# A change to a kernel

A Trainium2 kernel in raw Bass. Each change is traced through the code before it is run; then its result is given, and at the end why.

## The inputs

From the reference program:

~~~python
D_MODEL = 1024
BATCH = 1
SEQ = 512
DEPTH = 1
CHUNK = 64
Q_BLOCK = 128
DA_HEADS = 4
DA_HEAD_DIM = 64
DA_WIDTH = DA_HEADS * 2 * DA_HEAD_DIM
SB_HEADS = 8
SB_HEAD_DIM = 64
SB_WIDTH = SB_HEADS * SB_HEAD_DIM
MIX_WIDTH = DA_WIDTH + SB_WIDTH
IN_WIDTH = 3 * DA_WIDTH + 3 * SB_WIDTH
REL_BUCKETS = 32
REL_MAX_DIST = 128
N_GROUPS = 4
EXPERTS_PER_GROUP = 8
N_EXPERTS = N_GROUPS * EXPERTS_PER_GROUP
TOP_K = 2
EXPERT_HIDDEN = 512
MOE_BLOCK = 256
EPS = 1e-6
CTX_LEN = 256
GRID_W = 64
FOURIER_GROUPS = 4
FOURIER_GROUP_DIM = 128
FOURIER_WIDTH = FOURIER_GROUPS * FOURIER_GROUP_DIM
MLA_HEADS = 8
QK_NOPE_DIM = 64
QK_ROPE_DIM = 32
V_HEAD_DIM = 64
Q_LORA_RANK = 256
KV_LORA_RANK = 128
MIX_WIDTH_2 = FOURIER_WIDTH + MLA_HEADS * V_HEAD_DIM
KV_COL = FOURIER_WIDTH + Q_LORA_RANK
IN_WIDTH_2 = FOURIER_WIDTH + Q_LORA_RANK + KV_LORA_RANK + QK_ROPE_DIM
D_FF = -(-8 * D_MODEL // (3 * 256)) * 256
ROPE_BASE = 10000.0
NORM_EPS = 1e-6
_drawn_inputs = setup_inputs
def setup_inputs(seed=0):
    out = dict(first_inputs(seed))
    for name, value in second_inputs(seed + 1).items():
        if name != "x":
            out[name + "_2"] = value
    return out
def setup_inputs(seed=0):
    import zlib
    import numpy as np
    out = dict(_drawn_inputs(seed))
    spreads = {}
    factors = {'qn_g': 2.677,
     'kn_g': 3.153,
     'lam_q1': 62.068,
     'sb_out_g': 2.824,
     'b_router_g': 53.608,
     'b_router_e': 6.544,
     'ctx_2': 3.155,
     'g_q_a_2': 8.0,
     'g_kv_a_2': 2.978,
     'lam_k2': 2.77,
     'subln_g': 4.071,
     'g_ffn': 2.86,
     'b_ada_2': 3.83,
     'g_post_mix_2': 4.877,
     'g_pre_ffn_2': 3.261,
     'g_post_ffn_2': 4.54}
    for name, (base, spread) in spreads.items():
        noise = np.random.default_rng([zlib.crc32(name.encode()), seed]).standard_normal(out[name].shape)
        drawn = base * np.exp(spread * noise) if base else spread * noise
        out[name] = __import__('jax').numpy.asarray(drawn.astype(out[name].dtype))
    for name, factor in factors.items():
        out[name] = (out[name] * factor).astype(out[name].dtype)
    return out
~~~

## The kernel

This version passes the check below. Parts that the changes do not touch are left out, as marked.

~~~python
from contextlib import ExitStack
import numpy as np
import concourse.bass as bass
from concourse import mybir
F32 = mybir.dt.float32
F32R = mybir.dt.float32r
SBUF_BYTES = 229376
I32 = mybir.dt.int32
ALU = mybir.AluOpType
ACT = mybir.ActivationFunctionType
AX = mybir.AxisListType.X
EPS = 1e-6
# ... lines 13 to 42 left out
def three(e, o, lh, ll, rh, rl, first, last):
    mm(e, o, lh, rh, first, False)
    mm(e, o, lh, rl, False, False)
    return mm(e, o, ll, rh, False, last)
# ... lines 47 to 50 left out
def body(nc, ctx, I, out):
# ... lines 52 to 75 left out
    P = [ps[:, b, :] for b in range(8)]
# ... lines 77 to 131 left out
    UH, UL = ([again(f"{n}{k}", [128, 1024], "ring", SLOT * 3 + 2048 * k + a) for k in range(2)] for n, a in (("UH", 0), ("UL", 1024)))
# ... lines 133 to 160 left out
    WO_BANKS = [[0, 1, 2, 3], [6, 7, 4, 5]]
# ... lines 162 to 234 left out
    WH = [again(f"WH{k}", [128, 2048], o, 0) for k, o in enumerate(("B1", "TO"))]
    WL = [again(f"WL{k}", [128, 2048], o, 2048) for k, o in enumerate(("B1", "TO"))]
# ... lines 237 to 265 left out
    where, before, landed = [], [], []
# ... lines 267 to 284 left out
        before.append(max([j for j in range(i) if where[j] == k], default=None))
# ... lines 286 to 289 left out
    def slot_at(i, lo, hi):
        k = where[i]
        return ring[:, k, lo:hi] if k < NSLOT else (B3[:, 0:4096], B3[:, 4096:8192], TO)[k - NSLOT][:, lo:hi]
# ... lines 293 to 316 left out
    da_s, da_max, da_exp, da_w, da_T, da_wt, da_o, od_out = (
        sem(n) for n in ("da_s", "da_max", "da_exp", "da_w", "da_T", "da_wt", "da_o", "od_out"))
# ... lines 319 to 321 left out
    sbn_act, sbn_mm, sbn_out, od_sq, od_rs, od_nrm, od_T, od_hi, od_lo, so_hi, so_lo = (
        sem(n) for n in ("sbn_act", "sbn_mm", "sbn_out", "od_sq", "od_rs", "od_nrm", "od_T", "od_hi", "od_lo", "so_hi", "so_lo"))
    wo_hi, wo_lo, wo_mm, x1 = (sem(n) for n in ("wo_hi", "wo_lo", "wo_mm", "x1"))
# ... lines 325 to 336 left out
    spent = x_in + [prm_in, cst_in, ohb_in, brow_out, tbr_in, zero_out, eps_set, x_rstd, x_sq, xs_act, xn_act, xn_dve, qg_set, brow_mm, brow_cp,
                    xT_mm, hT_hi, hT_lo, proj_hi, proj_lo, proj_mm, dn_act, dn_mm, dqk_out, dv_out, sq_out, sk_out, sv_out,
                    tb_set, lam_dot, lam_exp, lam_set, cs_exp, cs_set, da_s, da_max, da_exp, da_w, da_q, da_r, da_T, da_wt, da_o, od_out,
                    ada_mm, ada_row, ada_T, ada_mod, tri_set, sb_z, sb_log, sb_relu, sb_lsel, sb_split, sb_s, sb_exp,
                    sb_asel, sb_oT, sbn_act, sbn_mm, sbn_out, od_sq, od_rs, od_nrm, od_T, od_hi, od_lo, so_hi, so_lo, wo_hi, x1,
                    sb_o, wo_lo, wo_mm, h2_sq, h2_rs, h2_T, h2c_act, h2c_dve, lg_mm, lg_cp, lg_T]
# ... lines 343 to 359 left out
    def consumed(j):
# ... lines 361 to 364 left out
        if j < I_EXP:
            return wo_lo, 4 * (j - I_WO) + 4
# ... lines 367 to 398 left out
    def sync(e):
# ... lines 400 to 425 left out
        e.wait_ge(wo_mm, 32)
# ... lines 427 to 453 left out
        for k in range(4):
            for c, n in ((slice(0, 1024), 2),) if k < 3 else ((slice(0, 512), 2), (slice(512, 1024), 4)):
# ... lines 456 to 509 left out
    def tensor(e):
# ... lines 511 to 537 left out
        for n in range(16):
            kind, u = n // 4, n % 4
            hi, lo = UH[n % 2][:, :], UL[n % 2][:, :]
            if kind < 2:
                hi, lo = (w.rearrange("p (c n) -> p c n", c=8) for w in (hi, lo))
# ... lines 543 to 547 left out
                for c in range(8):
# ... lines 549 to 552 left out
                    m = three(e, P[SK_BANKS[u] if kind else n], hi[:, c, :], lo[:, c, :], HH[:, c, :], HL[:, c, :], c == 0, c == 7)
# ... lines 554 to 559 left out
            else:
                hi, lo = (w.rearrange("p (c n) -> p c n", c=2) for w in (hi, lo))
# ... lines 562 to 566 left out
                for k in range(4):
# ... lines 568 to 573 left out
                    for c in range(2):
                        q = slice(128 * k, 128 * k + 128)
                        m = three(e, P[k if kind == 2 else DV_BANKS[k]], HH[:, 2 * u + c, q], HL[:, 2 * u + c, q], hi[:, c, :], lo[:, c, :],
                                  u == 0 and c == 0, u == 3 and c == 1)
                m.then_inc(proj_mm, 1)
            if n in ADA_AT:
                ada_product(ADA_AT[n])
        def place(i, c):
            lo = 256 if c == 3 else 0
            return P[3 * (i % 2) + min(c, 2)][:, lo:lo + 512 - 128 * c]
        def below(i, o, tri, tri_r, d):
            n, k = 512 - 128 * d, i % 2
            if n >= 256:
                mm(e, o, tri_r, LH[k][:, off[d]:off[d] + n], False, True)
                return mm(e, o, tri_r, LL[k][:, off[d]:off[d] + n], False, True)
            return mm(e, o, tri, LP[k][:, off[d]:off[d] + n], False, True)
        def projection(j):
            n = 16 + j
            hi, lo = (w[n % 2][:, :].rearrange("p (c n) -> p c n", c=8) for w in (UH, UL))
            if j:
                e.wait_ge(dqk_out, j)
            e.wait_ge(proj_lo, n + 1)
            for c in range(8):
                m = three(e, P[6], hi[:, c, :], lo[:, c, :], HH[:, c, :], HL[:, c, :], c == 0, c == 7)
            m.then_inc(proj_mm, 1)
        def head_norm(j):
            if j >= 3 and j % 2:
                e.wait_ge(sb_oT, (j - 1) // 2)
            if j == 0:
                e.wait_ge(ada_mod, 11)
            e.wait_ge(dn_act, 3 * j + 1)
            mm(e, P[7], blk, NORM[0], True, True).then_inc(dn_mm, 1)
        e.wait_ge(sv_out, 4)
        for i in range(10):
            if i == 1:
                e.wait_ge(dv_out, 4)
            if i < 8:
                m, r = i // 2, slice(64 * (i % 2), 64 * (i % 2) + 64)
                for g in (2, 1, 0):
                    if i >= 2:
                        e.wait_ge(sb_exp, 3 * (i - 2) + 3 - g)
                    for c in blocks[g]:
                        t = mm(e, place(i, c), sk[r, m, 128 * c:128 * c + 128], sq[r, m, 128 * c:512], c < 3, True)
                    t.then_inc(sb_z, 1)
            if 1 <= i < 9:
                head_norm(i - 1)
                if i == 1:
                    e.wait_ge(tri_set, 1)
                for g in (2, 1, 0):
                    e.wait_ge(sb_split, 6 * (i - 1) + 2 * (3 - g))
                    for c in blocks[g]:
                        o = place(i - 1, c)
                        t = below(i - 1, o, ntri, ntr, c)
                        for d in range(c + 1, 4):
                            t = below(i - 1, o[:, 128 * (d - c):512 - 128 * c], none, nor, d)
                    t.then_inc(sb_s, 1)
            if i < 8:
                if i == 0:
                    e.wait_ge(dv_out, 4)
                projection(i)
            if i >= 3 and i % 2:
                m = (i - 3) // 2
                e.wait_ge(dn_act, 3 * min(i - 1, 7) + 2)
                if m:
                    e.wait_ge(sb_oT, m)
                e.wait_ge(sb_asel, 8 * m + 8)
                for c in range(4):
                    for j, x in enumerate((2 * m, 2 * m + 1)):
                        t = mm(e, P[7][64 * j:64 * j + 64, 128 * c:512], sv[:, c, 64 * x:64 * x + 64],
                               AE[x % 3][:, off[c]:off[c] + 512 - 128 * c], c == 0, c == 3)
                t.then_inc(sb_o, 1)
        def wo_norm(m):
            if m:
                e.wait_ge(sbn_act, 3 * m - 1)
            if m == 2:
                e.wait_ge(od_out, 1)
            e.wait_ge(sbn_act, 3 * m + 1)
            mm(e, P[6 + m // 2], blk, SSQ, True, True).then_inc(sbn_mm, 1)
        def turn_rows(n):
            if n:
                e.wait_ge(od_lo, n)
            else:
                e.wait_ge(ada_mod, 23)
            e.wait_ge(od_nrm, n + 1)
            qt = 3 - n
# ... lines 659 to 684 stand in the diff
            qt, h = DA[i]
            w, p = 128 * qt + 128, 2 * (i % 2)
            if i >= 2:
                e.wait_ge(da_max, 2 * (i - 2) + 2)
            for j in range(2):
                m = mm(e, P[p + j][:, 0:w], dq[64 * j:64 * j + 64, h, 128 * qt:128 * qt + 128], dk[64 * j:64 * j + 64, h, 0:w], True, True)
            m.then_inc(da_s, 1)
        for i in range(18):
            if i == 0:
                da_scores(0)
                da_scores(1)
            elif i == 1:
                da_scores(2)
            else:
                qt, h = DA[i - 2]
                b = 6 + qt % 2
                if i >= 3:
                    e.wait_ge(da_wt, i - 2)
                e.wait_ge(da_w, 2 * (i - 2) + 2)
                for c in range(qt + 1):
                    t = e.transpose(P[4][:, 128 * c:128 * c + 128], E[(i - 2) % 3][0][:, 128 * c:128 * c + 128], ident)
# ... lines 706 to 711 stand in the diff
                    e.wait_ge(sbn_act, 5)
                if h == 0 and qt < 2:
                    e.wait_ge(od_out, 2 - qt)
                if h == 0 and qt == 1:
                    e.wait_ge(sbn_act, 11)
                e.wait_ge(da_wt, i - 1)
                m = acc(e, P[b][:, 128 * h:128 * h + 128],
                        [(WT[i % 2][:, 128 * c:128 * c + 128], dv[:, c, 128 * h:128 * h + 128]) for c in range(qt + 1)])
                m.then_inc(da_o, 1)
            if i in ADA_DA:
                ada_product(ADA_DA[i])
            if i - 1 in ADA_DA:
# ... lines 724 to 736 stand in the diff
        for c in range(8):
            if c == 0:
                e.wait_ge(x1, 8)
            for k in range(4):
                t = e.transpose(P[c][:, 128 * k:128 * k + 128], X[:, k, 128 * c:128 * c + 128], ident)
            t.then_inc(h2_T, 1)
        for c in range(8):
            e.wait_ge((h2c_dve, h2c_act)[c % 2], c // 2 + 1)
            m = mm(e, P[0][64 * (c % 2):64 * (c % 2) + 64, :], WR[:, c, :], h2T[:, c, :], c < 2, c >= 6)
        m.then_inc(lg_mm, 1)
        e.wait_ge(lg_cp, 1)
        for k in range(4):
            t = e.transpose(P[1][:, 128 * k:128 * k + 128], LT[:, 128 * k:128 * k + 128], ident)
        t.then_inc(lg_T, 1)
        idle_products(7)
        e.wait_ge(ms_set, 1)
        mm(e, P[2][:, 0:32], stri, MS[:, 0, :], True, True)
        mm(e, P[2][:, 32:160], ones, MS[:, 0:1, :].to_broadcast([128, 4, 32]), True, True)
        mm(e, P[2][:, 32:128], stri, MS[:, 1:4, :], False, True)
        for q in range(1, 4):
            m = mm(e, P[2][:, 32 * q + 32:160], ones, MS[:, q:q + 1, :].to_broadcast([128, 4 - q, 32]), False, True)
        m.then_inc(rank_mm, 1)
        idle_products(4)
        def gather(p):
            k = p % 2
            e.wait_ge(oh_set, 3 * p + 3)
            if p == 0:
                e.wait_ge(h2n, 4)
            for n in range(2):
                if p:
                    e.wait_ge(ga_xt, 2 * p - 1 + n)
                for q in range(4):
                    c = 4 * n + q
                    m = acc(e, P[n][:, 128 * q:128 * q + 128], [(xn[:, i, 128 * c:128 * c + 128], OH[k][:, i, :]) for i in range(4)])
                m.then_inc(ga_mm, 1)
        def turn(x):
            if x:
                e.wait_ge(ht_cp, x)
            e.wait_ge(up_hg, x + 1)
            for f in range(4):
                t = e.transpose(P[4][:, 64 * f:64 * f + 64], HG[x % 2][:, 128 * f:128 * f + 128], ident[0:64, 0:64])
            t.then_inc(hg_T, 1)
        def ctx_cols(c):
            if c:
                e.wait_ge(cT_dve, c)
            else:
                e.wait_ge(cr_dve, 2)
            for d in range(2):
                for k in range(2):
                    t = e.transpose(P[5][:, 256 * d + 128 * k:256 * d + 128 * k + 128], crows[:, k, 128 * (c + d):128 * (c + d) + 128], ident)
            t.then_inc(cT_mm, 1)
        gather(0)
        for x in range(NE + 1):
            if x < NE:
                i = I_EXP + 3 * x
                w13, b = [slot_at(i + k, 0, 4096).rearrange("p (w c n) -> p w c n", w=2, c=4) for k in range(2)], 2 + x % 2
                if x % 2 == 0:
                    e.wait_ge(ga_xt, x + 2)
                if x >= 2:
                    e.wait_ge(up_hg, x - 1)
                e.wait_ge(slot_in[where[i]], landed[i])
                for c in range(8):
                    if c == 4 and x:
                        turn(x - 1)
                    if c == 4:
                        e.wait_ge(slot_in[where[i + 1]], landed[i + 1])
                    xt = XT[x // 2 % 2][:, c, 64 * (x % 2):64 * (x % 2) + 64]
                    mm(e, P[b][64:128, :], xt, w13[c // 4][:, 0, c % 4, :], c == 0, c == 7)
                    m = mm(e, P[b][0:64, :], xt, w13[c // 4][:, 1, c % 4, :], c == 0, c == 7)
                    if c == 3:
                        m.then_inc(up_half, 1)
                m.then_inc(up_mm, 1)
            else:
                turn(x - 1)
            if x in (25, 26):
                ctx_cols(4 * (x - 25))
            if x % 2 == 1 and x + 1 < NE:
                gather(x // 2 + 1)
            if x >= 1:
                y = x - 1
# ... lines 817 to 928 left out
        def channels(g, b, mid_b):
            r = slice(128 * g, 128 * g + 128)
# ... lines 931 to 1025 left out
        def gate_up(f, r, banks, chunk):
            wh, wl = (w[f % 2][:, :].rearrange("p (c n) -> p c n", c=16) for w in (WH, WL))
            e.wait_ge(ws_lo, f + 1)
            for g, b in ((0, banks[0]), (8, banks[1])):
                for c in range(8):
                    if g == 0:
                        chunk(c)
                    m = three(e, P[b][:, r], wh[:, g + c, :], wl[:, g + c, :], XH[:, c, r], XL[:, c, r], c == 0, c == 7)
                m.then_inc(gu_mm, 1)
        for k in range(4):
# ... lines 1036 to 1051 left out
            if k == 3:
                e.wait_ge(h3_dve, 2)
                e.wait_ge(h3_act, 2)
                gate_up(0, slice(0, 256), (0, 1), lambda c: e.wait_ge(h3_lo, c + 1))
# ... lines 1056 to 1058 left out
        gate_up(0, slice(256, 512), (0, 1), lambda c: e.wait_ge(h3_lo, 8 + c + 1))
        for f in range(1, 22):
# ... lines 1061 to 1068 left out
            gate_up(f, slice(0, 512), (b, b + 1), lambda c: None)
        def down(f, k, w, q):
# ... lines 1071 to 1073 left out
            for h in range(2):
                m = three(e, P[2 * k + h], XH[:, x, 128 * k:128 * k + 128], XL[:, x, 128 * k:128 * k + 128],
# ... lines 1076 to 1097 left out
    def scalar(e):
# ... lines 1099 to 1152 left out
        def logs(i, g):
            lo, hi = grp[g]
            d, n = LP[i % 2][:, lo:hi], 9 * i + 3 * (2 - g)
# ... lines 1156 to 1158 left out
            e.activation(d, P[3 * (i % 2) + g][:, 0:hi - lo], ACT.Abs).then_inc(sb_log, 1)
# ... lines 1160 to 1163 left out
        def exps(y, g):
            lo, hi = grp[g]
# ... lines 1166 to 1168 left out
            e.activation(AE[y % 3][:, lo:hi], P[3 * (y % 2) + g][:, 0:hi - lo], ACT.Exp).then_inc(sb_exp, 1)
# ... lines 1170 to 1181 left out
                if j:
                    e.wait_ge(dqk_out, j)
                e.wait_ge(dn_mm, j + 1)
                ln(NORM[1], P[7], 64).then_inc(dn_act, 1)
                e.wait_ge(dn_act, 3 * j + 2)
                rsqrt(NORM[1]).then_inc(dn_act, 1)
                exps(j, 2)
            for g in (1, 0):
                if i < 8:
                    logs(i, g)
                if j >= 0:
                    exps(j, g)
            if i < 7:
                proj_high(17 + i)
        def wo_high(n):
            h, u = WO[n]
            if n % 4 == 0:
                e.wait_ge(slot_in[where[I_WO + h]], landed[I_WO + h])
            if n < 2:
                e.wait_ge(proj_mm, 24)
            else:
                e.wait_ge(wo_mm, 4 * n - 4)
            e.activation(UH[n % 2][:, :].rearrange("p (c n) -> p c n", c=2), slot(I_WO + h, 8, 512)[:, 2 * u:2 * u + 2, :],
                         ACT.Copy).then_inc(wo_hi, 1)
        def so_norm(m):
            if m:
                e.wait_ge(sbn_out, m)
            else:
                e.wait_ge(dqk_out, 8)
            e.wait_ge(sbn_mm, m + 1)
            ln(LW[:, 0:512], P[6 + m // 2], 64).then_inc(sbn_act, 1)
            e.wait_ge(sbn_act, 3 * m + 2)
            rsqrt(LW[:, 0:512]).then_inc(sbn_act, 1)
        def so_square(m):
            if m:
                e.wait_ge(sbn_mm, m)
            e.wait_ge(sb_oT, m + 1)
            e.activation(SSQ, oT[:, m, :], ACT.Square).then_inc(sbn_act, 1)
        def so_high(m):
            e.wait_ge(sbn_out, m + 1)
            e.activation(OHS[:, m, :], oT[:, m, :], ACT.Copy).then_inc(so_hi, 1)
        def od_rms(n):
            r = slice(12 - 4 * n, 16 - 4 * n)
            e.wait_ge(od_sq, 4 * n + 4)
            ln(rso[:, r], sso[:, r], 128).then_inc(od_rs, 1)
            e.wait_ge(od_rs, 2 * n + 1)
            rsqrt(rso[:, r]).then_inc(od_rs, 1)
        def od_high(n):
            qt = 3 - n
            e.wait_ge(od_T, n + 1)
            e.activation(OHD[:, :, 128 * qt:128 * qt + 128], P[5].rearrange("p (m n) -> p m n", m=4), ACT.Identity, scale=slg).then_inc(od_hi, 1)
        e.wait_ge(lam_set, 3)
        e.wait_ge(sb_o, 4)
        for i in range(18):
            y = i - 2
            if y >= 0:
                qt, h = DA[y]
                w = 128 * qt + 128
                if y >= 2:
                    e.wait_ge(da_o, y - 1)
                e.wait_ge(da_T, y + 1)
                e.activation(WT[y % 2][:, 0:w], P[4][:, 0:w], ACT.Copy).then_inc(da_wt, 1)
            if i < 16:
                w, k = 128 * DA[i][0] + 128, i % 3
                e.wait_ge(da_max, 2 * i + 2)
                for j in range(2):
                    e.activation(E[k][j][:, 0:w], E[k][j][:, 0:w], ACT.Exp, bias=mx[:, 2 * k + j:2 * k + j + 1], scale=-1.0,
                                 accum_out=zz[:, k:k + 1] if j else Z0[:, i:i + 1]).then_inc(da_exp, 1)
            if y >= 0 and h == 3:
                e.wait_ge(da_o, y + 1)
                e.wait_ge(da_r, 4 - qt)
                for g in range(4):
                    r = slice(128 * g, 128 * g + 128)
                    a = e.activation(OD[:, qt, r], P[6 + qt % 2][:, r], ACT.Copy, scale=Z0[:, y - 3 + g:y - 2 + g])
                a.then_inc(od_out, 1)
            if i in (2, 4, 7, 9):
                so_norm((2, 4, 7, 9).index(i))
            if i in (0, 2, 4, 7):
                so_square((0, 2, 4, 7).index(i))
            if i in (4, 6, 9, 11):
# ... lines 1262 to 1269 stand in the diff
        od_rms(3)
        od_high(3)
        for n in range(2, 8):
            wo_high(n)
        e.wait_ge(mod_set, 6)
        for k in range(4):
            e.wait_ge(x1, 5 + k)
            e.activation(junk, X[:, k, :], ACT.Square, accum_out=ss[:, k:k + 1]).then_inc(h2_sq, 1)
            e.wait_ge(h2_sq, k + 1)
        ln(rs, ss, 1024).then_inc(h2_rs, 1)
        e.wait_ge(h2_rs, 1)
        rsqrt(rs).then_inc(h2_rs, 1)
        for c in range(1, 8, 2):
            e.wait_ge(h2_T, c + 1)
            e.activation(h2T[:, c, :], P[c], ACT.Identity, scale=g_ffn[:, c:c + 1]).then_inc(h2c_act, 1)
        e.wait_ge(h2_rs, 2)
        for k in range(4):
            e.activation(xn[:, k, :], X[:, k, :], ACT.Identity, scale=rs[:, k:k + 1]).then_inc(h2n, 1)
        e.wait_ge(eg_sub, 1)
        e.activation(eg, eg, ACT.Exp).then_inc(eg_exp, 1)
        e.wait_ge(e2_sub, 1)
        e.activation(e2, e2, ACT.Exp).then_inc(eg_exp, 1)
        e.wait_ge(si_set, 1)
        for x in range(NE + 1):
            if x == 24:
                ln_exp_table()
                e.wait_ge(ctx_in, 16)
                for k in range(2):
                    e.activation(TMP[:, 3072:4096], crows[:, k, :], ACT.Square, accum_out=sso[:, k:k + 1]).then_inc(cr_act, 1)
                    e.wait_ge(cr_act, k + 1)
                ln(rso[:, 0:2], sso[:, 0:2], 1024).then_inc(cr_act, 1)
                e.wait_ge(cr_act, 3)
                rsqrt(rso[:, 0:2]).then_inc(cr_act, 1)
            if x < NE:
                if x:
                    e.wait_ge(up_hg, x)
                e.wait_ge(up_mm, x + 1)
                e.activation(SL, P[2 + x % 2][64:128, :], ACT.Silu).then_inc(up_sl, 1)
            if x >= 1:
                y = x - 1
                if y >= 2:
                    e.wait_ge(y_out[y % 2], 32 * (y // 2))
                e.wait_ge(dn_mm2, y + 1)
                e.activation(YS[y % 2], P[6 + y % 2], ACT.Copy).then_inc(ys_cp, 1)
                e.wait_ge(ys_cp, y + 1)
                for h in range(2):
                    e.dma_start(ydram[CAP * y:CAP * y + CAP, 512 * h:512 * h + 512], YS[y % 2][64 * h:64 * h + 64, :]).then_inc(y_out[y % 2], 16)
        ln_exp_table()
        e.wait_ge(cleared, 1)
        e.wait_ge(cx_mm, 1)
        e.activation(LW[:, 0:256], P[0][:, 0:256], ACT.Square).then_inc(cx_act, 1)
        e.wait_ge(cx_mm, 3)
        ln(LW[:, 256:512], P[2][:, 0:256], 128).then_inc(cx_act, 1)
        e.wait_ge(cx_act, 2)
        rsqrt(LW[:, 256:512]).then_inc(cx_act, 1)
        for m in range(4):
            e.wait_ge(cx_mm, 5 + m)
            e.activation(KB[2 * m + 1][0:64, 0:256], P[3 + m][64:128, 0:256], ACT.Copy).then_inc(cx_act, 1)
        for k in range(2):
            e.wait_ge(y_out[k], NE * 16)
        e.wait_ge(cx_dve, 7)
        passes(act_pass)(e)
        def turned_rows(k):
            e.wait_ge(xo_T, 2 * k + 2)
            for c in range(4, 8):
                e.activation(hT[:, c, 128 * k:128 * k + 128], P[2 * k + 1][:, 128 * c - 512:128 * c - 384], ACT.Identity,
                             scale=Am[:, c, 0:1], bias=MOD[:, c, 0:1]).then_inc(hT_act, 1)
        ln_exp_table()
        e.wait_ge(ov_done, 1)
        for k in range(4):
            e.wait_ge(xo, 2 * k + 2)
            e.activation(jc, X[:, k, :], ACT.Square, accum_out=ss[:, k:k + 1]).then_inc(xo_act, 1)
            e.wait_ge(xo_act, 4 * k + 1)
            ln(rs[:, k:k + 1], ss[:, k:k + 1], 1024).then_inc(xo_act, 1)
            e.wait_ge(xo_act, 4 * k + 2)
            rsqrt(rs[:, k:k + 1]).then_inc(xo_act, 1)
            e.wait_ge(xo_act, 4 * k + 3)
            e.activation(DR[k], ident, ACT.Identity, scale=rs[:, k:k + 1]).then_inc(xo_act, 1)
            if k >= 2:
                turned_rows(k - 2)
# ... lines 1350 to 1459 left out
        def modulated_half(s):
            r = slice(256 * s, 256 * s + 256)
# ... lines 1462 to 1537 left out
    def vector(e):
# ... lines 1539 to 1554 left out
        def proj_low(n):
            w, u = slot(I_PROJ[n // 4], 8, 512), n % 4
            src = w[:, 2 * u:2 * u + 2, :] if n // 4 in (2, 3) else w[:, :, 128 * u:128 * u + 128]
            hi, lo = (x[n % 2][:, :].rearrange("p (c n) -> p c n", c=src.shape[1]) for x in (UH, UL))
            e.wait_ge(proj_hi, n + 1)
            minus(lo, src, hi).then_inc(proj_lo, 1)
# ... lines 1561 to 1610 left out
            e.tensor_copy(dv[:, k, :], P[DV_BANKS[k]]).then_inc(dv_out, 1)
        e.wait_ge(qg_set, 1)
        for i in range(10):
            for g in (2, 1, 0):
                if i < 8:
                    k, (lo, hi), (a, b) = i % 2, grp[g], split[g]
                    d, n = LP[k][:, lo:hi], 3 * i + 2 - g
                    e.wait_ge(sb_log, 3 * n + 3)
                    e.scalar_tensor_tensor(out=d, in0=P[3 * k + g][:, 0:hi - lo], scalar=0.0, in1=d, op0=ALU.max,
                                           op1=ALU.add).then_inc(sb_relu, 1)
                    e.wait_ge(sb_lsel, 4 * i + 4 - g)
                    e.tensor_copy(LH[k][:, a:b], LP[k][:, a:b]).then_inc(sb_split, 1)
                    e.wait_ge(sb_split, 2 * n + 1)
                    minus(LL[k][:, a:b], LP[k][:, a:b], LH[k][:, a:b]).then_inc(sb_split, 1)
                if g == 2 and 1 <= i <= 8:
                    j = i - 1
                    e.wait_ge(dn_act, 3 * j + 3)
                    times((dq, dk)[j // 4][:, j % 4, :], P[6], (qg, kg)[j // 4], NORM[1], ALU.mult).then_inc(dqk_out, 1)
            if i < 7:
                proj_low(17 + i)
            if i >= 3 and i % 2:
                m = (i - 3) // 2
                e.wait_ge(sb_o, m + 1)
                e.tensor_copy(oT[:, m, :], P[7]).then_inc(sb_oT, 1)
        def so_gain(m):
            e.wait_ge(sbn_act, 3 * m + 3)
            times(oT[:, m, :], oT[:, m, :], sbg, LW[:, 0:512], ALU.mult).then_inc(sbn_out, 1)
        def so_low(m):
            e.wait_ge(so_hi, m + 1)
            minus(OLS[:, m, :], oT[:, m, :], OHS[:, m, :]).then_inc(so_lo, 1)
        def od_squares(n):
            e.wait_ge(od_out, n + 1)
            for g in range(12 - 4 * n, 16 - 4 * n):
                q = 4 * n + g - (12 - 4 * n)
                if q:
                    e.wait_ge(od_sq, q)
                e.tensor_tensor_reduce(jk, odv[:, g, :], odv[:, g, :], 1.0, 0.0, ALU.mult, ALU.add, sso[:, g:g + 1]).then_inc(od_sq, 1)
        def od_normed(n):
            o = odv[:, 12 - 4 * n:16 - 4 * n, :]
            e.wait_ge(od_rs, 2 * n + 2)
            e.tensor_tensor(o, o, rso[:, 12 - 4 * n:16 - 4 * n].unsqueeze(2).to_broadcast([128, 4, 128]), ALU.mult).then_inc(od_nrm, 1)
        def od_low(n):
            q = slice(128 * (3 - n), 512 - 128 * n)
            e.wait_ge(od_hi, n + 1)
            times(OLD[:, :, q], P[5].rearrange("p (m n) -> p m n", m=4), slg, OHD[:, :, q], ALU.subtract).then_inc(od_lo, 1)
        def wo_low(n):
            h, u = WO[n]
            hi, lo = (x[n % 2][:, :].rearrange("p (c n) -> p c n", c=2) for x in (UH, UL))
            e.wait_ge(wo_hi, n + 1)
            minus(lo, slot(I_WO + h, 8, 512)[:, 2 * u:2 * u + 2, :], hi).then_inc(wo_lo, 1)
        e.wait_ge(tbr_in, 64)
        e.memset(TB[0:64, :, 0:64], -NEG).then_inc(tb_set, 1)
        e.wait_ge(tb_set, 1)
        for i in range(17):
            if i < 16:
                qt, h = DA[i]
                w, k, p = 128 * qt + 128, i % 3, 2 * (i % 2)
                if i >= 3:
                    e.wait_ge(da_T, i - 2)
                e.wait_ge(da_s, i + 1)
                for j in range(2):
                    e.tensor_tensor_reduce(E[k][j][:, 0:w], P[p + j][:, 0:w], TB[:, h, w - 1::-1], 1.0, 3e38,
                                           ALU.add, ALU.min, mx[:, 2 * k + j:2 * k + j + 1]).then_inc(da_max, 1)
            if i - 1 in ADA_DA:
                ada_rows(ADA_DA[i - 1])
            if i >= 1:
                y = i - 1
                w, k = 128 * DA[y][0] + 128, y % 3
                r1 = rz[:, k:k + 1]
                e.wait_ge(da_exp, 2 * y + 2)
                e.reciprocal(r1, zz[:, k:k + 1]).then_inc(da_q, 1)
                e.wait_ge(da_q, y + 1)
                times(r1, r1, nlam, Z0[:, y:y + 1], ALU.mult).then_inc(da_w, 1)
                e.wait_ge(da_w, 2 * y + 1)
                times(E[k][0][:, 0:w], E[k][1][:, 0:w], r1, E[k][0][:, 0:w], ALU.add).then_inc(da_w, 1)
                if y % 4 == 3:
                    e.reciprocal(Z0[:, y - 3:y + 1], Z0[:, y - 3:y + 1]).then_inc(da_r, 1)
            if i - 1 in ADA_DA:
                ada_cols(ADA_DA[i - 1])
            if i in (3, 5, 8, 10):
# ... lines 1691 to 1704 stand in the diff
        od_low(3)
        for n in range(2, 10):
            if n < 8:
                wo_low(n)
            if n == 2:
                e.wait_ge(ada_mod, 24)
                step = Steps(e, mod_set)
                step(e.tensor_scalar(Am, MOD[:, 8:16, :], 1.0, None, ALU.add))
                step(e.tensor_tensor(Am, Am, g_pre.unsqueeze(2).to_broadcast([128, 8, 2]), ALU.mult))
                step(e.tensor_scalar(Af, MOD[:, 32:40, 0], 1.0, None, ALU.add))
                step(e.tensor_tensor(Af, Af, g_pref, ALU.mult))
                step(e.tensor_tensor(GPm, MOD[:, 16:24, 0], g_post, ALU.mult))
                step(e.tensor_tensor(GPf, MOD[:, 40:48, 0], g_postf, ALU.mult))
            if n in (5, 9):
                h = n // 4 - 1
                for k in range(4):
                    xs = X[:, k, 512 * h:512 * h + 512]
                    e.wait_ge(wo_mm, 16 * h + 12 + k + 1)
                    e.tensor_tensor(xs, P[WO_BANKS[h][k]], xs, ALU.add).then_inc(x1, 1)
        for c in range(0, 8, 2):
            e.wait_ge(h2_T, c + 1)
            e.tensor_scalar(h2T[:, c, :], P[c], g_ffn[:, c:c + 1], None, ALU.mult).then_inc(h2c_dve, 1)
        e.wait_ge(lg_mm, 1)
        e.tensor_copy(LT, P[0]).then_inc(lg_cp, 1)
        step = Steps(e, rt_step)
        def tt(o, a, b, op):
            step(e.tensor_tensor(o, a, b, op))
        def red(o, a, op):
            step(e.tensor_reduce(o, a, AX, op))
        def first_max(l, n):
            top, eq, hot, ix = tmp(4), tmp(4, n), tmp(4, n), tmp(4)
            red(top, l, ALU.max)
            tt(eq, l, bc(top, n), ALU.is_equal)
            tt(eq, eq, mid(i99[:, 0:n], 4), ALU.mult)
            red(ix, eq, ALU.min)
            tt(hot, mid(i99[:, 0:n], 4), bc(ix, n), ALU.is_equal)
            return top, hot
        pl = P[1].rearrange("p (t n) -> p t n", t=4)
        e.wait_ge(h2_rs, 2)
        e.wait_ge(lg_T, 1)
        tt(L, pl[:, :, 0:36], bc(rs, 36), ALU.mult)
        tt(L2, pl[:, :, 64:100], bc(rs, 36), ALU.mult)
        tt(L, L, L2, ALU.add)
        tt(L, L, mid(brt, 4), ALU.add)
        gtop, goh = first_max(lg, 4)
        pick, l8, l8b = tmp(4, 8, 4), tmp(4, 8), tmp(4, 8)
        tt(pick, L[:, :, 4:36].rearrange("p t (g n) -> p t n g", g=4), goh.unsqueeze(2).to_broadcast([128, 4, 8, 4]), ALU.mult)
        red(l8, pick, ALU.add)
        top1, oh1 = first_max(l8, 8)
        step(e.scalar_tensor_tensor(out=l8b, in0=oh1, scalar=NEG, in1=l8, op0=ALU.mult, op1=ALU.add))
        top2, oh2 = first_max(l8b, 8)
        for j, hot in enumerate((oh1, oh2)):
            tt(MM[:, j].rearrange("p t (g n) -> p t g n", g=4), hot.unsqueeze(2).to_broadcast([128, 4, 4, 8]), bc(goh, 8), ALU.mult)
        e.tensor_tensor(MS, MM[:, 0], MM[:, 1], ALU.add).then_inc(ms_set, 1)
        ej, wk, rank, S0, cnt, cond = tmp(2, 4), tmp(2, 4, 32), tmp(2, 4), tmp(2, 4), tmp(32), tmp(2, 4)
        tt(wk, MM, each(iexp), ALU.mult)
        red(ej, wk, ALU.add)
        step(e.tensor_scalar(S0, ej, float(CAP), None, ALU.mult))
        e.wait_ge(rank_mm, 1)
        tt(wk, MM, P[2][:, 0:128].rearrange("p (t n) -> p t n", t=4).unsqueeze(1).to_broadcast([128, 2, 4, 32]), ALU.mult)
        step(e.tensor_copy(cnt, P[2][:, 128:160]))
        red(rank, wk, ALU.add)
        tt(S0, S0, rank, ALU.add)
        step(e.tensor_scalar(cond, rank, CAP - 0.5, 2.0 * NE * CAP, ALU.is_gt, ALU.mult))
        e.tensor_tensor(S0, S0, cond, ALU.add).then_inc(s0_set, 1)
        e.wait_ge(s0_set, 1)
        def one_hot(p):
            k = p % 2
            if p >= 2:
                e.wait_ge(ga_mm, 2 * p - 2)
            if p:
                e.wait_ge(oh_set, 3 * p)
            for j, dst in ((0, OH[k]), (1, OHX)):
                e.scalar_tensor_tensor(out=dst, in0=bc((S if p else S0)[:, j, :], 128), scalar=-128.0 * p, in1=mid(iota, 4),
                                       op0=ALU.add, op1=ALU.is_equal).then_inc(oh_set, 1)
            e.wait_ge(oh_set, 3 * p + 2)
            e.tensor_tensor(OH[k], OH[k], OHX, ALU.add).then_inc(oh_set, 1)
        def gathered(p):
            k = p % 2
            if p >= 2:
# ... lines 1785 to 1894 left out
        def turned(g, b):
# ... lines 1896 to 1898 left out
            for h in range(4):
                r = slice(32 * h, 32 * h + 32)
# ... lines 1901 to 1985 left out
        def ffn_low(n):
# ... lines 1987 to 1990 left out
            hi, lo = (w[n % 2][:, :].rearrange("p (c n) -> p c n", c=src.shape[1]) for w in (WH, WL))
            e.wait_ge(ws_hi, n + 1)
            minus(lo, src, hi).then_inc(ws_lo, 1)
        def modulated_half(s):
            r = slice(256 * s, 256 * s + 256)
# ... lines 1996 to 2012 left out
        for k in range(4):
# ... lines 2014 to 2020 left out
            gained(k, gpm, slice(0, 1024), gm_dve, 2 * k)
# ... lines 2022 to 2040 left out
        for k in range(4):
            e.wait_ge(gf_act, 3 * k + 3)
            for c, n in ((slice(0, 1024), 2 * k),) if k < 3 else ((slice(0, 512), 6), (slice(512, 1024), 8)):
# ... lines 2044 to 2156 left out
~~~

## The check

Each version is built for the chip and then run in the instruction-level simulator with its race detector on. The run must end, and the outputs must be finite and agree with the reference within bounds. A version can fail by a data race, a semaphore race, a deadlock, NaN or inf, wrong values, a read of memory that it has not written, or a refusal by the build. The simulator fills memory that was never written with NaN and refuses most reads of bytes that still belong to an earlier tile.

## Change 1, to the kernel above

~~~diff
--- before.py
+++ after.py
@@ -659,26 +659,26 @@
             for m in range(4):
                 t = e.transpose(P[5][:, 128 * m:128 * m + 128], OD[:, qt, 128 * m:128 * m + 128], ident)
             t.then_inc(od_T, 1)
-        def out_projection(n):
+        def out_part(n, k):
             h, u = WO[n]
             hi, lo = (w[n % 2][:, :].rearrange("p (c n) -> p c n", c=2) for w in (UH, UL))
             rh, rl = (OHD, OLD) if u < 2 else (OHS, OLS)
-            if n < 2:
-                e.wait_ge(so_lo, 2 * n + 2)
-            if n == 0:
-                e.wait_ge(da_max, 32)
-            if n == 2:
-                e.wait_ge(od_lo, 4)
-            if n == 4:
-                e.wait_ge(od_out, 4)
-                e.wait_ge(da_wt, 16)
-            e.wait_ge(wo_lo, n + 1)
-            for k in range(4):
-                for c in range(2):
-                    q = slice(128 * k, 128 * k + 128)
-                    m = three(e, P[WO_BANKS[h][k]], rh[:, 2 * (u % 2) + c, q], rl[:, 2 * (u % 2) + c, q], hi[:, c, :], lo[:, c, :],
-                              n % 4 == 0 and c == 0, n % 4 == 3 and c == 1)
-                m.then_inc(wo_mm, 1)
+            if n == 0 and k % 2 == 0:
+                e.wait_ge(da_max, 30 + k)
+            if k == 0:
+                if n < 2:
+                    e.wait_ge(so_lo, 2 * n + 2)
+                if n == 2:
+                    e.wait_ge(od_lo, 4)
+                if n == 4:
+                    e.wait_ge(od_out, 4)
+                    e.wait_ge(da_wt, 16)
+                e.wait_ge(wo_lo, n + 1)
+            for c in range(2):
+                q = slice(128 * k, 128 * k + 128)
+                m = three(e, P[WO_BANKS[h][k]], rh[:, 2 * (u % 2) + c, q], rl[:, 2 * (u % 2) + c, q], hi[:, c, :], lo[:, c, :],
+                          n % 4 == 0 and c == 0, n % 4 == 3 and c == 1)
+            m.then_inc(wo_mm, 1)
         e.wait_ge(dqk_out, 8)
         e.wait_ge(sb_exp, 24)
         def da_scores(i):
@@ -706,6 +706,8 @@
                 t.then_inc(da_T, 1)
                 if i + 1 < 16:
                     da_scores(i + 1)
+                if i >= 15:
+                    out_part(0, i - 15)
                 if i == 2:
                     e.wait_ge(sb_oT, 4)
                 if h == 0 and qt == 2:
@@ -724,13 +726,18 @@
                 ada_turn(ADA_DA[i - 1])
             if i in (1, 3, 6, 8):
                 wo_norm((1, 3, 6, 8).index(i))
-            if i in (12, 14):
-                turn_rows(i // 2 - 6)
+            if i in (12, 16):
+                turn_rows(i // 4 - 3)
+        out_part(0, 3)
         turn_rows(2)
-        out_projection(0)
+        out_part(1, 0)
+        out_part(1, 1)
+        out_part(1, 2)
         turn_rows(3)
-        for n in range(1, 8):
-            out_projection(n)
+        out_part(1, 3)
+        for n in range(2, 8):
+            for k in range(4):
+                out_part(n, k)
         def idle_products(n):
             for _ in range(n):
                 mm(e, P[3], ones, CST[:, 0:512], True, True)
@@ -1262,8 +1269,8 @@
                 so_high((4, 6, 9, 11).index(i))
             if i in (7, 11, 15):
                 od_rms(i // 4 - 1)
-            if i in (13, 15):
-                od_high((i - 13) // 2)
+            if i in (13, 17):
+                od_high((i - 13) // 4)
             if i in (12, 14):
                 wo_high(i // 2 - 6)
         od_high(2)
@@ -1691,14 +1698,15 @@
                 so_gain((3, 5, 8, 10).index(i))
             if i in (5, 7, 10, 12):
                 so_low((5, 7, 10, 12).index(i))
+            if i == 14:
+                od_low(0)
             if i in (6, 10, 14):
                 od_squares((i - 6) // 4)
             if i in (8, 12, 16):
                 od_normed((i - 8) // 4)
-            if i in (14, 16):
-                od_low((i - 14) // 2)
             if i in (13, 15):
                 wo_low((i - 13) // 2)
+        od_low(1)
         od_squares(3)
         od_low(2)
         od_normed(3)
~~~

### Trace

1. The diff, hunk by hunk.
- Tensor: `out_projection(n)` becomes `out_part(n, k)`, one k per call. The `da_max` wait is 30 at n = 0, k = 0 and 32 at n = 0, k = 2. The other waits sit under `k == 0`. Banks are `WO_BANKS[h][k]`, semaphore `wo_mm`.
- Tensor: `out_part(0, i - 15)` at i = 15, 16, 17, inside the DA loop.
- Tensor: `turn_rows(1)` moves from i = 14 to i = 16 (P[5], `od_T`). After the loop the order is part (0,3), turn 2, parts (1,0) to (1,2), turn 3, part (1,3), then n = 2..7.
- Scalar: `od_high(1)` moves from i = 15 to i = 17.
- Vector: `od_low(0)` stays at i = 14 but goes before `od_squares(2)`. `od_low(1)` moves from i = 16 to after the loop.

2. Index arithmetic. `i // 4 - 3` gives 0 at 12 and 1 at 16. `(i - 13) // 4` gives 0 at 13 and 1 at 17. `out_part(0, i - 15)` gives k = 0, 1, 2, and the call after the loop gives k = 3. For n = 1 the calls are 0, 1, 2, 3. For n = 2..7 the loop gives every k. In all there are 8 × 4 = 32 increments of `wo_mm`, in the old (n, k) order. This agrees with `e.wait_ge(wo_mm, 32)`. The names h, u, m, c and q are local to `out_part`, so the loop's own `qt, h` survive for the `h == 0` tests and for `P[b][:, 128 * h:...]`.

3. Do early projections overwrite scores still being read? Scores for i use p = 2·(i % 2), so score 14 is in banks 0 and 1, and score 15 is in banks 2 and 3. Score 14 is issued at tensor i = 13, and score 15 at i = 14 through `da_scores(i + 1)`. At i = 15 the test `i + 1 < 16` is false, so nothing more is scored. Vector reads them with two reductions per i, each `.then_inc(da_max, 1)`. Reading 14 completes at 30, and reading 15 at 32. Part (0,0) writes bank 0 after 30. Part (0,1) writes bank 1, covered by the same 30. Part (0,2) waits 32 and writes bank 2. Part (0,3) writes bank 3 behind it. The split wait matches the banks exactly.

4. Are the accumulation groups intact? For n = 0, c = 0 the first product carries the first flag in its own bank. The PSUM page of the Trainium skill says that such a matmul clears the whole bank's bits on the quadrants written. Bank 0's group opens at i = 15. Apart from the parts themselves, later matmuls in the loop are transposes into P[4], outputs into P[6 + qt % 2], and the turn into P[5]. None of these touch banks 0..3. At i = 15 score 15 has already been issued to banks 2 and 3, and those banks get their first flag at parts (0,2) and (0,3). The groups stay in separate banks and close at n = 3, c = 1.

5. Operands of part (0,0). The waits are `so_lo` ≥ 2 and `wo_lo` ≥ 1. Vector runs `so_low` at 5, 7, 10, 12, and `wo_low(0)` at i = 13. `so_low` waits `so_hi`, and `wo_low` waits `wo_hi`, so the high halves are ordered too. The list WO is defined in left-out lines, but the reads and thresholds per n are unchanged. For n = 1, k = 0 waits `so_lo` 4 and `wo_lo` 2, the latter from vector i = 15. Later k values follow on the same engine, so the k = 0 waits still hold.

6. Reuse of UH/UL. `wo_high(n)` for n ≥ 2 waits `wo_mm` ≥ 4n − 4. For n = 2 that is 4, all four parts of n = 0. For n = 3 it is 8, after part (1,3). `wo_low(n)` follows `wo_hi`. The x1 wait at h = 0 is 13 + k, the k-th increment of n = 3. The counts close.

7. P[5] handover. `turn_rows(0)` at i = 12 waits `ada_mod` 23 and `od_nrm` 1. `od_high(0)` reads after `od_T` 1, and `od_low(0)` waits `od_hi` 1 and increments `od_lo` to 1. `turn_rows(1)` waits `od_lo` 1 and `od_nrm` 2; the latter comes from vector i = 12. Both readers are finished. `od_low(1)` gives `od_lo` 2, which turn 2 needs, and `od_low(2)` gives 3 for turn 3. Scalar and vector readers alternate through `od_hi`, so they do not collide in bank 5. ADA's bank choice is in left-out lines. Its sequence is unchanged, and the turn only moves later behind the same first wait.

8. Can vector i = 14 stall now that `od_low(0)` precedes `od_squares(2)`? `od_low(0)` needs scalar i = 13, which needs tensor i = 12 for `od_T`. In the same scalar trip y = 11 has h = 3, which waits `da_o` 12 from tensor i = 13. Tensor 13 waits `da_w` 24, produced at vector i = 12, and `da_wt` 12, from the start of scalar 13. No edge reaches vector 14. `od_squares(2)` waits `od_out` 3, also from scalar 13. `od_rms(2)` at scalar 15 then gets `od_sq` 12.

9. Tensor trips 15 to 17.
- Tensor 15 waits `da_w` 28 (vector 14), then `da_max` 30 (already past) and `wo_lo` 1 (vector 13). It then waits `da_wt` 14 from the start of scalar 15, which needs `da_T` 14, incremented before part (0,0), and `da_o` 12.
- Tensor 16 waits `da_w` 30 (vector 15). That vector trip runs `wo_low(1)` needing `wo_hi` 2 from scalar 14, which has no new dependency. Turn 1 then needs `od_lo` 1 from vector 14.
- Tensor 17 waits `da_w` 32 from vector 16, then `da_max` 32 already holds. The vector's `od_normed(2)` needs `od_rs` 6 from scalar 15. `da_wt` 16 comes from the start of scalar 17, before `od_high(1)`.
No ring forms.

10. The tail. Scalar 17 sets `od_out` 4 after `da_o` 16, then `od_high(1)` after `od_T` 2. Vector runs `od_low(1)`, then `od_squares(3)`, reaching `od_sq` 16. Tensor turn 2 waits `od_lo` 2 and `od_nrm` 3, then gives `od_T` 3. Scalar `od_high(2)` precedes `od_rms(3)`; vector `od_squares(3)` precedes `od_low(2)`, so `od_sq` 16 does not depend on `od_hi` 3. `od_normed(3)` then gives `od_nrm` 4, and turn 3 proceeds with `od_lo` 3. `od_lo` 4 for n = 2 follows `od_high(3)`. `wo_high(2)` comes after `od_high(3)` on scalar and needs only `wo_mm` 4, while turn 3 needs nothing from it.

11. Second half banks. n = 4 writes banks 6, 7, 4, 5. The k = 0 call waits `od_out` 4 and `da_wt` 16, and `od_lo` 4 was waited at n = 2. These cover all four banks before the first write of any.

12. Weighing. No new operand form, buffer or dtype enters. The riskiest access is part (0,0) writing bank 0 while the DA loop is still running; `da_max` ≥ 30 closes it, and ≥ 32 closes banks 2 and 3. The moved turn is closed by `od_lo` 1. The left-out ADA helpers are the main residue. The forecast is that the version passes.

Verdict before the run: it passes the check (chance of passing: 93 in 100).

### Result

The version passed the check. It also gave the right result on a Trainium2 chip.

## Why change 1 passed

A near version deadlocked:

~~~text
DeadlockException: Deadlock detected!
simulate(): machine quiescent with 12 timeline(s) still parked — deadlock:
  Core 0: ACT waits for PE, PE waits for ACT.
  The program has branches, so an instruction said to be still to come may never run.
  Core 0: ACT is stuck at I-1281 (Activation, kernel.py:1239): od_T (Sem179) is 1 and must be >= 2. PE I-5559 (Matmult, kernel.py:660) would add 1, but comes 5 instructions after I-5553, where PE is stuck; 10 more instructions would add to it.
[cut]
~~~

From that version to this one:

~~~diff
--- before.py
+++ after.py
@@ -1270,6 +1270,6 @@
             if i in (7, 11, 15):
                 od_rms(i // 4 - 1)
-            if i in (13, 15):
-                od_high((i - 13) // 2)
+            if i in (13, 17):
+                od_high((i - 13) // 4)
             if i in (12, 14):
                 wo_high(i // 2 - 6)
@@ -1699,6 +1699,6 @@
             if i in (5, 7, 10, 12):
                 so_low((5, 7, 10, 12).index(i))
-            if i in (14, 16):
-                od_low((i - 14) // 2)
+            if i == 14:
+                od_low(0)
             if i in (6, 10, 14):
                 od_squares((i - 6) // 4)
@@ -1707,4 +1707,5 @@
             if i in (13, 15):
                 wo_low((i - 13) // 2)
+        od_low(1)
         od_squares(3)
         od_low(2)
~~~

The easiest break is a ring between PE and ACT around the moved `turn_rows(1)`. Tensor trip 16 runs `e.wait_ge(da_wt, i - 1)`, that is 15, before reaching `turn_rows(1)`. `da_wt` 15 is the copy into `WT` at the start of scalar trip 16, where y = 14. Scalar must therefore leave trip 15 without needing `od_T` 2. The line `if i in (13, 17): od_high((i - 13) // 4)` ensures that, because `od_high(1)` comes in trip 17, after both `da_wt` 15 and `da_wt` 16.

The near version kept `if i in (13, 15)`. Its scalar trip 15 waits for `od_T` 2 inside `od_high(1)`. The message shows this: ACT at I-1281 has `od_T` at 1 and needs 2, while PE is stuck at I-5553, five instructions before I-5559. The message does not name PE's wait; by the code it is likely `da_wt` 15. The deciding rule is from the code: each queue issues in order, and a wait must not stand ahead of the increment its producer needs.

The early projections hold because `da_max` 30 covers the readers of banks 0 and 1, and `da_max` 32 covers those of banks 2 and 3.

The trace in hindsight. The forecast was right. Step 9 came closest to the deciding place: it put `da_wt` 16 at the start of scalar 17, "before `od_high(1)`". For tensor 16 it listed `da_w` 30 and turn 1's `od_lo` 1 but left out `da_wt` 15, the wait that probably closed the ring in the near version. Its "No ring forms" was therefore true but not fully shown. Step 4 passed over `ada_product`, whose banks stand in left-out lines; step 7 said so for the ADA helpers, and step 12 called them the main residue. The pass settles that doubt for the simulator, and the chip run gave the right result.

To carry over. When a producer's step moves to a later trip of one engine's loop, check every wait that engine makes before the new place, and confirm that each of them, whichever engine supplies it, can be met without anything that stands behind the consumer engine's wait for the moved step.
